# A change to a kernel

A Trainium2 kernel in Tile. Each change is traced through the code before it is run; then its result is given, and at the end why.

## The inputs

From the reference program:

~~~python
D_MODEL = 1024
BATCH = 1
SEQ = 256
DEPTH = 2
GRID_W = 64
CTX_LEN = 256
EPS = 1e-6
ROPE_BASE = 10000.0
N_MOD = 9
N_MOD_CTX_LAST = 5
N_BRANCH = 4
BRANCH_W = 512
FFN_HIDDEN = 2816
MLA_HEADS = 4
MLA_NOPE = 128
MLA_ROPE = 64
MLA_V = 128
MLA_Q_RANK = 256
MLA_KV_RANK = 256
MLA_BLOCK = 128
HY_W = 512
HY_EMB = 33
HY_FILT = 64
HY_SHORT = 3
HY_FAST_PCT = 0.3
HY_SLOW_PCT = 1.5
HY_TARGET = 1e-2
S5_W = 512
S5_H = 16
S5_G = S5_W // S5_H
S5_P = 64
NA_HEADS = 8
NA_DIM = 64
NA_WIN_R = 8
NA_WIN_C = 16
IN_SPLITS = (MLA_KV_RANK, MLA_ROPE, NA_HEADS * NA_DIM, NA_HEADS * NA_DIM, S5_W,
             MLA_Q_RANK, NA_HEADS * NA_DIM, 3 * HY_W, N_BRANCH * D_MODEL)
N_KV_SIDE = 5
N_IN = sum(IN_SPLITS)
N_CTX_COLS = sum(IN_SPLITS[:N_KV_SIDE])
kernel_name = 'hybrid_mla_hyena_s5_natten_block'
~~~

The reference program's inputs, by name, type and shape:

~~~text
x: float32 [1, 256, 1024]
c: float32 [1, 1024]
ctx: float32 [1, 256, 1024]
c_ctx: float32 [1024]
w_mod: float32 [2, 1024, 9216]
b_mod: float32 [2, 9216]
norm_g: float32 [2, 6, 1024]
ffn_w_in: float32 [2, 2, 1024, 5632]
ffn_w_out: float32 [2, 2, 2816, 1024]
w_in: float32 [2, 1024, 8256]
mla_g_q: float32 [2, 256]
mla_g_kv: float32 [2, 256]
mla_w_uq: float32 [2, 256, 4, 192]
mla_w_ukv: float32 [2, 256, 4, 256]
na_rpb: float32 [2, 8, 15, 31]
hy_conv_w: float32 [2, 3, 1536]
hy_conv_b: float32 [2, 1536]
hy_bias: float32 [2, 512]
hy_w1: float32 [2, 33, 64]
hy_b1: float32 [2, 64]
hy_freq1: float32 [2, 64]
hy_w2: float32 [2, 64, 64]
hy_b2: float32 [2, 64]
hy_freq2: float32 [2, 64]
hy_w3: float32 [2, 64, 1024]
s5_lam_re: float32 [2, 2, 32, 64]
s5_lam_im: float32 [2, 2, 32, 64]
s5_log_dt: float32 [2, 2, 32]
s5_b_re: float32 [2, 2, 32, 64, 16]
s5_b_im: float32 [2, 2, 32, 64, 16]
s5_c_re: float32 [2, 2, 32, 16, 64]
s5_c_im: float32 [2, 2, 32, 16, 64]
s5_d: float32 [2, 512]
s5_w_glu: float32 [2, 512, 1024]
s5_b_glu: float32 [2, 1024]
w_branch: float32 [2, 4, 512, 1024]
w_out: float32 [2, 1024, 1024]
~~~

## The kernel

This version passes the check below. Parts that the changes do not touch are left out, as marked.

~~~python
import math
from contextlib import ExitStack
import numpy as np
import concourse.bass as bass
import concourse.tile as tile
from concourse import mybir
from concourse.masks import make_identity
F32 = mybir.dt.float32
F32R = mybir.dt.float32r
BF16 = mybir.dt.bfloat16
AF = mybir.ActivationFunctionType
ALU = mybir.AluOpType
AX = mybir.AxisListType
P = 128
D = 1024
KT = 8
L = 2
NF = 22
NTOK = 512
EPS = 1e-6
EBASE = float(np.float32(np.e))
RMS_D = 32.0
Z_CKV, Z_KR, Z_NK, Z_U, Z_CQ, Z_NQ, Z_HY, Z_GATE = 0, 2, 3, 7, 11, 13, 17, 29
def _rope_swap():
    i = np.arange(64).reshape(2, 2, 16)
    return i[:, ::-1, :].reshape(64)
def _constants():
    f32 = np.float32
# ... lines 29 to 33 left out
    fwd = np.stack([cf, -sf], 0).reshape(2, 2, P, 256).transpose(2, 0, 1, 3)
    inv = np.stack([cf.T, -sf.T], 0).reshape(2, 2, P, 256).transpose(2, 0, 1, 3) / 256.0
# ... lines 36 to 45 left out
    c["decay"] = np.exp(-t01 * deltas).astype(f32).reshape(2, P, 512).transpose(1, 0, 2)
# ... lines 47 to 51 left out
    cos = np.stack([cs, cs], 2).reshape(256, 64).T
    sin = np.stack([-sn, sn], 2).reshape(256, 64).T
# ... lines 54 to 60 left out
    e = np.zeros((4, 32, 16), f32)
    e[:, :16] = np.eye(16)
    c["eye16"] = e.reshape(P, 16)
    return c
NFIN = 6
RAW0 = 16
WPF = 2
OW = 1.0
JB = 8
def layout(i):
    i = {k: np.asarray(v) for k, v in i.items()}
    o = {}
    o["ctx"] = i["ctx"].reshape(2, P, D)
    o["x"] = i["x"].reshape(2, P, D)
# ... lines 75 to 80 stand in the diff
    o["fin"] = i["ffn_w_in"].reshape(L, 2, KT, P, 2, NF, P).transpose(0, 1, 5, 4, 3, 2, 6)
    def outw(w, nk):
        s = w.shape[:-2]
        ns = len(s)
        r = w.reshape(s + (nk, P, 2, 512))
        na = (nk - NFIN) // 2
        a = r[..., : 2 * na, :, :, :].reshape(s + (na, 2, P, 2, 512))
        pre = tuple(range(ns))
        a = a.transpose(pre + (ns + 3, ns, ns + 2, ns + 1, ns + 4))
        b = w.reshape(s + (nk, P, D))[..., nk - NFIN :, :, :]
        return a, b
    o["foa"], o["fob"] = outw(i["ffn_w_out"], NF)
    o["woa"], o["wob"] = outw(i["w_out"], KT)
# ... lines 94 to 100 left out
    o["winf"] = fm.reshape(L, KT, P, 61, P).transpose(0, 3, 2, 1, 4)
    o["winv"] = part(3).reshape(L, 2, 4, P, 2, 256).transpose(0, 4, 1, 3, 2, 5)
    o["gq"] = i["mla_g_q"].reshape(L, 2, P).transpose(0, 2, 1)
    o["gkv"] = i["mla_g_kv"].reshape(L, 2, P).transpose(0, 2, 1)
    uq = i["mla_w_uq"]
    uq = np.concatenate([uq, uq[..., 128 + _rope_swap()]], -1)
    o["wuq"] = uq.reshape(L, 2, P, 2, 2, 256).transpose(0, 3, 2, 1, 4, 5)
    o["wukv"] = i["mla_w_ukv"].reshape(L, 2, P, 2, 2, 256).transpose(0, 3, 2, 1, 4, 5)
# ... lines 109 to 112 left out
    o["rpb"] = i["na_rpb"][:, :, dr, dc].reshape(L, 4, 2, 2, P, 256).transpose(0, 1, 4, 2, 3, 5)
    o["cw"] = i["hy_conv_w"].reshape(L, 3, 12, P).transpose(0, 3, 2, 1)
    o["cb"] = i["hy_conv_b"].reshape(L, 12, P).transpose(0, 2, 1)
    o["hyd"] = i["hy_bias"].reshape(L, 1, 512)
    o["hw1"], o["hw2"], o["hw3"] = i["hy_w1"], i["hy_w2"], i["hy_w3"]
    o["hv"] = np.stack([i["hy_b1"], i["hy_freq1"], i["hy_b2"], i["hy_freq2"]], -1)
    def sp(a):
        return a.reshape(L, 2, 2, 8, 2, 64).transpose(4, 5, 0, 3, 1, 2).reshape(P, 64)
    dt = np.broadcast_to(i["s5_log_dt"][..., None], (L, 2, 32, 64))
    o["s5p"] = np.stack([sp(i["s5_lam_re"]), sp(i["s5_lam_im"]), sp(dt)], 1)
    def bp(a):
        return a.reshape(L, 2, 2, 8, 2, 64, 16).transpose(0, 3, 4, 5, 1, 2, 6)
    def cp(a):
        return a.reshape(L, 2, 2, 8, 2, 16, 64).transpose(0, 3, 4, 6, 1, 2, 5)
    o["s5bc"] = np.stack(
        [bp(i["s5_b_re"]), bp(i["s5_b_im"]), cp(i["s5_c_re"]), cp(i["s5_c_im"])], 4
    ).reshape(L, 8, P, 4, 64)
    d = i["s5_d"].reshape(L, 2, 8, 2, 16)
    d = np.concatenate([d, d], -1)
    o["s5d"] = d.transpose(1, 3, 4, 0, 2).reshape(P, L, 8)
    o["wglu"] = i["s5_w_glu"].reshape(L, 4, P, 2, 4, P).transpose(0, 4, 2, 1, 3, 5)
    o["bglu"] = i["s5_b_glu"].reshape(L, 8, P).transpose(0, 2, 1)
    o["wbr"] = i["w_branch"].reshape(L, 4, 4, P, 4, 256).transpose(0, 1, 4, 3, 2, 5)
    o.update(_constants())
    return {k: np.ascontiguousarray(v) for k, v in o.items()}
def build(tc, A):
    nc = tc.nc
    V, S, G, T = nc.vector, nc.scalar, nc.gpsimd, nc.tensor
    st = ExitStack()
    PS = bass.MemoryType.PSUM
    def pool(stack, name, bufs=1, space=None, side=None):
        if space is None:
            return stack.enter_context(tc.tile_pool(name=name, bufs=bufs, side=side, reuse_waits="tile"))
        return stack.enter_context(tc.tile_pool(name=name, bufs=bufs, space=space))
    def dma(o, i):
        return nc.sync.dma_start(o, i)
    def after(*ins):
        stack = ExitStack()
        for i in ins:
            stack.enter_context(tc.issue_after(i.ins))
        return stack
    with st, tc.manual_schedule(engines={mybir.EngineType.PE}):
        cp = pool(st, "cp")
        hp = pool(st, "hp")
        wp = pool(st, "wp", 3)
        rp = pool(st, "rp", 4)
        sp = pool(st, "sp", 2)
        psa = pool(st, "psa", 4, PS)
        psy = pool(st, "psy", 4, PS)
        dp = pool(st, "dp", 1, bass.MemoryType.DRAM)
        ident = cp.tile([P, P], F32, name="ident")
        make_identity(nc, ident)
        mhalf = cp.tile([P, 4], F32, name="mhalf")
        V.memset(mhalf, -0.5)
        ones = cp.tile([P, 1], F32, name="ones")
# ... lines 168 to 177 left out
        mark = {}
        def wchunk(src, shape, place=None):
            w = rp.tile(shape, F32, tag="raw", name="raw")
            dma(w, src)
            wh = place() if place else wp.tile(shape, F32R, tag="wh", name="wh")
            wl = place() if place else wp.tile(shape, F32R, tag="wl", name="wl")
            mark["wh"] = S.activation(wh, w, AF.Copy)
            mark["wl"] = V.tensor_tensor(wl, w, wh.bitcast(F32), op=ALU.subtract)
            return wh, wl
# ... lines 187 to 192 left out
        def split(hi, lo, src, scale=1.0):
            S.activation(hi, src, AF.Copy, scale=scale)
# ... lines 195 to 198 left out
        def rstd(ss0, ss1, n, w=1):
# ... lines 200 to 205 left out
            mark["pool"] = G.tensor_tensor(r[:, :w], v[:, :w], mhalf[:, :w], op=ALU.pow)
            return r
        md = [cp.tile([P, 2, 72], F32, name=f"md{l}") for l in range(L)]
        ngt = [cp.tile([P, 6, KT], F32, name=f"ng{l}") for l in range(L)]
        bmt = [cp.tile([P, 72], F32, name=f"bm{l}") for l in range(L)]
        for l in range(L):
            dma(ngt[l], A["ng"][l])
            dma(bmt[l], A["bmod"][l])
        def mod_steps(l, js, act, raw=None):
            if callable(act):
                act = act()
            for j in js:
                ss = [1] if l == 1 and j >= 5 else [0, 1]
                for k in range(KT):
                    w = raw() if raw else rp.tile([P, D], F32, tag="raw", name="raw")
# ... lines 221 to 223 left out
                    for s in ss if both else [1]:
# ... lines 225 to 227 left out
                        V.scalar_tensor_tensor(
                            jk, w, 0.5, act[s], op0=ALU.mult, op1=ALU.mult, accum_out=md[l][:, s, c : c + 1]
                        )
                    if not both and (0 in ss or k % 2):
                        s = ss[0]
                        G.tensor_tensor(w, w, act[s], op=ALU.mult)
                        S.activation(w, w, AF.Copy, scale=0.5, accum_out=md[l][:, s, c : c + 1])
                    n = 4 if raw else KT
                    if (k + 1) % n == 0:
                        for s in ss:
                            m = md[l][:, s, c + 1 - n : c + 1]
                            V.tensor_tensor(m, m, bmt[l][:, c + 1 - n : c + 1], op=ALU.add)
                    yield
        def mod_flow(l, js, act, raw=None):
# ... lines 242 to 244 left out
            ws, back = {}, []
            def load(n):
                if n < len(tiles):
                    j, k = tiles[n]
                    ws[n] = raw() if raw else rp.tile([P, D], F32, tag="raw", name="raw")
                    (G.dma_start if raw else dma)(ws[n], A["wmod"][l, j, k])
            def finish():
                while back:
                    back.pop(0)()
            def sums(w, s, c):
                with after(mark["wh"]):
                    S.activation(w, w, AF.Copy, scale=0.5, accum_out=md[l][:, s, c : c + 1])
            def bias(j, ss):
                for s in ss:
                    m = md[l][:, s, j * KT : (j + 1) * KT]
                    V.tensor_tensor(m, m, bmt[l][:, j * KT : (j + 1) * KT], op=ALU.add)
            if raw:
                load(0)
                yield
            for n, (j, k) in enumerate(tiles):
                finish()
                if not raw:
                    load(n)
                c = j * KT + k
                w = ws.pop(n)
                ss = [1] if l == 1 and j >= 5 else [0, 1]
                both = l == 0 and j >= JB
                fast = ss if both else [1]
                slow = [s for s in ss if s not in fast]
                for s in fast:
                    jk = sp.tile([P, D], BF16, tag="sq", name="jk", bufs=1)
                    with after(mark["wl"]):
                        V.scalar_tensor_tensor(
                            jk, w, 0.5, act[s], op0=ALU.mult, op1=ALU.mult, accum_out=md[l][:, s, c : c + 1]
                        )
                for s in slow:
                    G.tensor_tensor(w, w, act[s], op=ALU.mult)
                    back.append(lambda w=w, s=s, c=c: sums(w, s, c))
                if k == KT - 1:
                    back.append(lambda j=j, ss=ss: bias(j, ss))
                if raw:
# ... lines 286 to 291 stand in the diff
        def pre_coeff(l, base, gi, streams):
            a = cp.tile([P, 2, KT], F32, tag="pa", name="pa", bufs=2)
            for s in streams:
                V.scalar_tensor_tensor(
                    a[:, s], md[l][:, s, (base + 1) * KT : (base + 2) * KT], 1.0, ngt[l][:, gi], op0=ALU.add, op1=ALU.mult
                )
                V.tensor_scalar(a[:, s], a[:, s], RMS_D, None, op0=ALU.mult)
            return lambda s, k: (a[:, s, k : k + 1], md[l][:, s, base * KT + k : base * KT + k + 1])
        def gate_rows(l, base, gi, fac, streams):
            gr = cp.tile([P, 2, D], F32, tag="grow", name="grow", bufs=1)
            gc = cp.tile([P, 2, KT], F32, tag="gc", name="gc", bufs=2)
            for s in streams:
                V.scalar_tensor_tensor(
                    gc[:, s], md[l][:, s, (base + 2) * KT : (base + 3) * KT], fac * RMS_D, ngt[l][:, gi], op0=ALU.mult, op1=ALU.mult
                )
            s0, n = streams[0], len(streams)
            ps = psy.tile([P, 512], F32, tag="py", name="psg")
            T.transpose(ps[: n * KT, :P], gc[:, s0:].rearrange("p s k -> p (s k)"), ident)
            gs = sp.tile([P, 512], F32, tag="t", name="gs")[:, :P]
            S.activation(gs[: n * KT], ps[: n * KT, :P], AF.Copy)
            gd = dp.tile([1, 2 * D], F32, tag="gd", name="gd", bufs=2)
            dma(gd[:, : n * D].rearrange("o (k p) -> (o k) p", p=P), gs[: n * KT])
            dma(gr[:, s0:].rearrange("p s d -> p (s d)"), gd[:, : n * D].to_broadcast([P, n * D]))
            return gr
        def new_h():
            hh = hp.tile([P, KT, NTOK], F32R, tag="hh", name="hh")
            hl = hp.tile([P, KT, NTOK], F32R, tag="hl", name="hl")
# ... lines 319 to 322 left out
        def norm_rows(xr, ss):
            r = rstd(ss[:, 0:1], ss[:, 1:2], D)
            xn = [sp.tile([P, 512], F32, tag="xn", name="xn", bufs=4) for _ in range(2)]
            mark["xn"] = V.tensor_scalar(xn[0], xr[:, :512], r[:, :1], None, op0=ALU.mult)
            S.activation(xn[1], xr[:, 512:], AF.Copy, scale=r[:, :1])
            return xn
        def norm_turn(xn, hfs=(0, 1)):
            pts = {}
            for hf in hfs:
                pts[hf] = (psy if hf else psa).tile([P, 512], F32, tag="py" if hf else "pa", name="pt")
# ... lines 333 to 336 left out
        def norm_cols(pts, t, coeff, h, hfs=(0, 1), swap=0):
            s = t // 2
            hh, hl = h
            c = slice(t * P, (t + 1) * P)
            for hf in hfs:
# ... lines 342 to 349 left out
                ks = slice(hf * 4, hf * 4 + 4)
                if hf == swap:
                    V.tensor_copy(hh[:, ks, c], h3)
                else:
                    mark["act"] = S.activation(hh[:, ks, c], h3, AF.Copy)
                mark["dve"] = V.tensor_tensor(hl[:, ks, c], h3, hh[:, ks, c].bitcast(F32), op=ALU.subtract)
        def boundary(m, ys, xr, nxt):
# ... lines 357 to 359 left out
            for d in range(2):
                mark["ssq"] = sumsq(ss, d, ys[d])
                tt.append(sp.tile([P, 512], F32, tag="t", name="tt"))
# ... lines 363 to 365 left out
            for d in range(2):
                dd = slice(d * 512, (d + 1) * 512)
                mark["stt"] = V.scalar_tensor_tensor(xr[:, dd], tt[d], r[:, :1], xr[:, dd], op0=ALU.mult, op1=ALU.add)
# ... lines 369 to 378 left out
            def turn(hfs=(0, 1)):
                if not box:
                    box.append(norm_turn(xn))
                norm_cols(box[0], m, nxt["coeff"], nxt["h"], hfs)
            return turn
        def outproj(lhs, nk, wa, wb, toks, nxt, xpool2, place, step=lambda w: None):
# ... lines 385 to 394 left out
            for d in range(2):
                for m in toks:
                    pl, tg = (psy, "py") if d == 0 else (psa, "pa")
                    ys[m][d] = pl.tile([P, 512], F32, tag=tg, name="y")
                for c in range(na):
                    wh, wl = wchunk(wa[d, c], [P, 2, 512])
                    for j in range(2):
                        for m in toks:
                            om(m, d, 2 * c + j, wh[:, j], wl[:, j])
# ... lines 404 to 406 left out
            for i, m in enumerate(toks):
                xr = (xpool2() if i < 2 else xp).tile([P, D], F32, tag="xr", name="xr", bufs=2)
                dma(xr, nxt["src"][m])
                for d in range(2):
                    dd = slice(d * 512, (d + 1) * 512)
# ... lines 412 to 415 left out
                late.append(boundary(m, ys[m], xr, nxt))
            if nxt["out"] is not None:
                return []
            if len(toks) == 2:
                with after(mark["ssq"], mark["stt"]):
                    late[0]([0])
                with after(mark["xn"]):
# ... lines 423 to 426 left out
        LAT, CTX = slice(256, 512), slice(0, 256)
# ... lines 428 to 435 left out
        def unit(l, i, h, f, ab, cs_all):
            hh, hl = h
            box, done, joint_ = [], {}, [False]
            def run(cs, upto=KT):
                if not box:
                    box.append(wchunk(A["fin"][l, i, f, ab], [P, KT, P]))
                    box.append(None)
# ... lines 443 to 447 left out
                if box[1] is None:
                    box[1] = psa.tile([P, 512], F32, tag="pa", name="pin")
                (wh, wl), ps = box
                mm3(ps[:, c], [(wh[:, k], wl[:, k], hh[:, k, c], hl[:, k, c]) for k in range(k0, upto)], k0 == 0, upto == KT and not (joint and c is LAT))
# ... lines 452 to 455 left out
        def ffn(l, i, h, late, toks, nxt, gp, step, rows, fill, begun=(), xpool2=None):
            g = []
            begun = list(begun)
            cs_all = slice(min(toks) * P, NTOK)
            def new_unit(f, ab):
                return begun.pop(0) if begun else unit(l, i, h, f, ab, cs_all)
            def gate(f, ps):
# ... lines 463 to 468 left out
                g.append((gg[:, 0], gg[:, 1]))
            for f in range(NF):
                u = [new_unit(f, ab) for ab in range(2)]
                if late and f == 0:
                    u2 = [new_unit(1, ab) for ab in range(2)]
                    pss = []
                    def keep(v):
                        def run(cs):
                            ps = v(cs)
                            if cs is CTX:
                                pss.append(ps)
# ... lines 480 to 494 left out
            def lhs(kt, m):
                ms = slice(m * P, (m + 1) * P)
# ... lines 497 to 507 left out
        def act_load():
            a = [xp.tile([P, D], F32, tag="xr", name="act") for _ in range(2)]
            for s in range(2):
                dma(a[s], actd[s].to_broadcast([P, D]))
# ... lines 512 to 516 left out
        def ahead(stack, gp, name, slices):
# ... lines 518 to 521 left out
            gen = s5_tables(E, L - 1, slices, tabd, sds, tq, lambda: psy.tile([P, 512], F32, tag="py", name="pn"))
# ... lines 523 to 533 left out
        def stepper(gens, total, skip=0):
            todo = [g for g, _ in gens]
            rate = sum(c for _, c in gens) / total
            state = {"credit": 0.0, "skip": skip}
            def step(weight):
                if state["skip"]:
                    state["skip"] -= 1
                    return
                state["credit"] += rate * weight
                while todo and state["credit"] > 1e-6:
                    try:
                        next(todo[0])
                        state["credit"] -= 1.0
                    except StopIteration:
                        todo.pop(0)
            return step
        class Gates:
            def __init__(self, stack, name, before=None):
                self.stack, self.name, self.before, self.pools = stack, name, before or {}, []
            def __call__(self, i):
                while len(self.pools) <= i:
                    n = len(self.pools)
                    if n in self.before:
# ... lines 557 to 567 stand in the diff
                V.scalar_tensor_tensor(acf, acg, 1.0, acf, op0=ALU.add, op1=ALU.mult)
                for s in range(2):
                    for hf in range(2):
                        ps = psa.tile([P, 512], F32, tag="pa", name="psr")
                        for j in range(4):
                            T.matmul(
                                ps[:, j * P : (j + 1) * P],
                                lhsT=acf[:, s, hf * 4 + j : hf * 4 + j + 1].to_broadcast([P, P]),
                                rhs=ident,
                                start=True,
                                stop=True,
                            )
                        S.activation(act[s][:, hf * 512 : (hf + 1) * 512], ps, AF.Copy)
                    dma(actd[s], act[s][0:1])
                xs0, xn0, pt0 = {}, {}, {}
                for t in TALL:
                    xs0[t] = tp.tile([P, D], F32, name=f"x0_{t}")
                raw0 = lambda: tp.tile([P, D], F32, tag="raw0", name="raw0", bufs=RAW0)
                ms0 = mod_steps(0, [0], act, raw0)
                pm = [psy.tile([P, 512], F32, tag="py", name="pm1") for _ in range(2)]
                def rows0(t, load=True):
                    if load:
# ... lines 590 to 594 left out
                row = tp.tile([2, D], F32, name="mrow")
                ca = cp.tile([P, 2, KT], F32, tag="pa", name="pa", bufs=2)
                co = lambda s, k: (ca[:, s, k : k + 1], md[0][:, s, k : k + 1])
                h = new_h()
                begun = [unit(0, 0, h, f, ab, slice(0, NTOK)) for f, ab in ((0, 0), (0, 1), (1, 0))]
                late = []
                def ctx_cols(t):
                    norm_cols(norm_turn(xn0[t], [0]), t, co, h, [0])
                    late.append(lambda: norm_cols(norm_turn(xn0[t], [1]), t, co, h, [1], t % 2))
# ... lines 604 to 614 left out
                for hf in range(2):
                    hs = slice(hf * 512, (hf + 1) * 512)
                    kc = slice(KT + hf * 4, KT + hf * 4 + 4)
                    for q in range(4):
                        next(ms0)
                        w = raw0()
                        mark["sp"] = dma(w, A["wm1"][hf, q])
                        for k in range(2):
                            T.matmul(
                                pm[hf][0:2],
                                lhsT=acf[:, :, 2 * q + k],
# ... lines 626 to 637 left out
                    S.activation(row[:, hs], pm[hf][0:2], AF.Copy, scale=0.5)
                    for f in START[4] if hf else ():
                        f()
                    pmt = psy.tile([P, 512], F32, tag="py", name="pmt")
                    for k in range(4):
                        T.transpose(pmt[:, 2 * k : 2 * k + 2], row[:, hs][:, k * P : (k + 1) * P], ident[:2, :2])
                    pmv = pmt[:, :8].rearrange("p (k s) -> p s k", s=2)
                    for s in (1, 0):
                        V.tensor_tensor(md[0][:, s, kc], pmv[:, s], bmt[0][:, kc], op=ALU.add)
                        V.scalar_tensor_tensor(
                            ca[:, s, hf * 4 : hf * 4 + 4], md[0][:, s, kc], 1.0, ngt[0][:, 0, hf * 4 : hf * 4 + 4], op0=ALU.add, op1=ALU.mult
                        )
                        V.tensor_scalar(ca[:, s, hf * 4 : hf * 4 + 4], ca[:, s, hf * 4 : hf * 4 + 4], RMS_D, None, op0=ALU.mult)
                    for t in TLAT:
                        norm_cols(pt0[t], t, co, h, [hf], t % 2)
                for f in START[5]:
# ... lines 654 to 659 stand in the diff
                with tc.high_priority(offset=-300), after(mark["sp"], mark["pool"], mark["dve"]):
                    setup_s5(tc, A, s5d, tp5, dma, cmul)
            gp(1)
            hs = ExitStack()
            hyp = hs.enter_context(tc.tile_pool(name="hym", bufs=1, reuse_waits="tile"))
            def close_hy():
                for _ in hyg:
                    pass
                hs.close()
            gp.before[2] = close_hy
            hyg = hyena_filters(tc, A, hyp, psy, Hd, dma, cp, sp, rp, split)
            def fill0():
                nxt.update(src=xsrc, out=None, keep=TALL, coeff=pre_coeff(0, 3, 2, [0, 1]), h=new_h())
            acts = []
            def acts0():
                if not acts:
# ... lines 676 to 682 stand in the diff
                half[0] += 1
                if half[0] % 2 == 0:
                    with after(mark["sp"], mark["dve"]):
                        next(hyg, None)
            late = ffn(0, 0, h, late, TALL, nxt, gp, step0, lambda: gate_rows(0, 0, 1, 0.5, [0, 1]), fill0, begun)
            h = nxt["h"]
        E = dict(locals())
        for l in range(L):
            last = l == L - 1
            toks = TLAT if last else TALL
            streams = [1] if last else [0, 1]
            nx = dict(src=xd, out=None, keep=toks)
            late = mixer(E, l, h, late, toks, streams, nx)
            h = nx["h"]
            with ExitStack() as fs:
                gp = Gates(fs, f"B{l}")
# ... lines 699 to 701 left out
                else:
# ... lines 703 to 705 left out
                    x1, raw1 = mod_ring(fs, "mrB")
# ... lines 707 to 710 left out
                    st1 = stepper([(mod_flow(0, [8], act1, raw1), 10), (mod_flow(1, [0, 1, 2], act1, raw1), 26)], 48, 4)
                    tg1 = ahead(fs, gp, "s5p", range(0, 3))
# ... lines 713 to 717 left out
            if not last:
                with ExitStack() as fs:
                    gp = Gates(fs, "C")
# ... lines 721 to 723 left out
                    x2, raw2 = mod_ring(fs, "mrC")
                    st2 = stepper([(mod_flow(1, [3, 4, 5, 6, 7, 8], act_load, raw2), 50)], 54, 4)
                    tg2 = ahead(fs, gp, "s5q", range(3, 8))
# ... lines 727 to 736 left out
    V.tensor_scalar(q, q, 0.25, None, op0=ALU.mult)
    V.tensor_tensor(z, q, q, op=ALU.mult)
# ... lines 739 to 741 left out
        V.scalar_tensor_tensor(s, s, k, z, op0=ALU.add, op1=ALU.mult)
    V.scalar_tensor_tensor(s, s, 1.0, q, op0=ALU.add, op1=ALU.mult)
    V.tensor_scalar(c, z, -1.0 / 3628800.0, None, op0=ALU.mult)
    for k in (1.0 / 40320.0, -1.0 / 720.0, 1.0 / 24.0, -0.5):
        V.scalar_tensor_tensor(c, c, k, z, op0=ALU.add, op1=ALU.mult)
    for _ in range(2):
        V.tensor_tensor(z, s, s, op=ALU.mult)
        V.scalar_tensor_tensor(s, c, 1.0, s, op0=ALU.add, op1=ALU.mult)
        V.tensor_scalar(s, s, 2.0, None, op0=ALU.mult)
        V.tensor_scalar(c, z, -2.0, None, op0=ALU.mult)
def reduce2pi(V, n, r, ang):
# ... lines 753 to 755 left out
    c2 = float(np.float32(np.round((two_pi - c1) * 2.0**20) / 2.0**20))
    c3 = float(np.float32(two_pi - c1 - c2))
    V.tensor_scalar(n, ang, float(np.float32(1.0 / two_pi)), magic, op0=ALU.mult, op1=ALU.add)
# ... lines 759 to 762 left out
def hyena_filters(tc, A, hp, psy, Hd, dma, cp, sp, rp, split):
    nc = tc.nc
    V, S, T = nc.vector, nc.scalar, nc.tensor
    zft = hp.tile([33, 256], F32, name="zft")
    dma(zft, A["zft"])
    raw = rp.tile([P, D], F32, tag="raw", name="raw")
    dma(raw, A["dftf"].rearrange("p a b k -> p (a b k)"))
    dft = cp.tile([P, 2, D], F32R, tag="grow", name="dft0", bufs=1)
    split(dft[:, 0], dft[:, 1], raw)
    dft = dft.rearrange("p w (a b k) -> p w a b k", a=2, b=2)
    dec = hp.tile([P, 2, 512], F32, name="dec0")
    dma(dec, A["decay"])
    for l in range(L):
        hv = hp.tile([64, 4], F32, tag="hv", name="hv")
        dma(hv, A["hv"][l])
        w1 = hp.tile([33, 64], F32, tag="w1", name="w1")
        dma(w1, A["hw1"][l])
        w2 = hp.tile([64, 64], F32, tag="w2", name="w2")
        dma(w2, A["hw2"][l])
        raw = rp.tile([P, D], F32, tag="raw", name="raw")
        dma(raw[0:64], A["hw3"][l])
        w3 = hp.tile([P, D], F32R, tag="w3", name="w3")
        w3l = hp.tile([P, D], F32R, tag="w3l", name="w3l")
        nc.gpsimd.memset(w3l[64:128].bitcast(F32), 0.0)
        for r in (slice(0, 64), slice(64, 128)):
            S.activation(w3[r], raw[0:64], AF.Copy)
        V.tensor_tensor(w3l[0:64], raw[0:64], w3[0:64].bitcast(F32), op=ALU.subtract)
        hyd = hp.tile([1, 512], F32, tag="hyd", name="hyd")
# ... lines 791 to 794 left out
        for i, w in enumerate((w1, w2)):
            ps = psy.tile([P, 512], F32, tag="py", name="psm")
            T.matmul(ps[:64, :256], lhsT=w, rhs=cur, start=True, stop=True)
            a = hp.tile([64, 256], F32, tag="a", name="a")
            n = hp.tile([64, 256], F32, tag="n", name="n")
# ... lines 800 to 804 left out
            cur = hp.tile([64, 256], F32, tag="cur", name="cur")
# ... lines 806 to 808 left out
        c2 = hp.tile([P, 256], F32R, tag="c2", name="c2")
        S.activation(c2[0:64], cur, AF.Copy)
        V.tensor_tensor(c2[64:128], cur, c2[0:64].bitcast(F32), op=ALU.subtract)
        fsd = []
        for nt in range(2):
            f12 = []
            for j in range(2):
                ps = psy.tile([P, 512], F32, tag="py", name="psm")
                c = slice(nt * P, (nt + 1) * P)
                js = slice(j * 512, (j + 1) * 512)
                T.matmul(ps, lhsT=c2[:, c], rhs=w3[:, js], start=True, stop=False)
                T.matmul(ps, lhsT=c2[:, c], rhs=w3l[:, js], start=False, stop=True)
                f = hp.tile([P, 512], F32, tag="f12", name="f12", bufs=2)
                V.tensor_tensor(f, ps, dec[:, nt], op=ALU.mult)
# ... lines 823 to 829 stand in the diff
                hi = hp.tile([P, 512], F32R, tag="sh", name="sh", bufs=4)
                lw = sp.tile([P, 512], F32R, tag="xn", name="sl", bufs=4)
                split(hi, lw, su)
                pair.append((hi, lw))
            fsd.append(pair)
            yield
        yield
        for ri in range(2):
            for kt in range(2):
                ps = psy.tile([P, 512], F32, tag="py", name="psm")
                for nt in range(2):
                    c = slice(kt * P, (kt + 1) * P)
                    for i, (a, b) in enumerate(((0, 0), (0, 1), (1, 0))):
# ... lines 843 to 849 left out
                H = hp.tile([P, 512], F32, tag="f12", name="H", bufs=2)
                S.activation(H, ps, AF.Copy)
# ... lines 852 to 861 left out
def setup_s5(tc, A, s5d, tp, dma, cmul):
    nc = tc.nc
    V, S, G = nc.vector, nc.scalar, nc.gpsimd
    C = L * 32
    tab = tp.tile([P, C, S5_TAB], F32, name="s5tab")
    t5 = s5_views(tab)
    kr, ki, r8 = (t5[k] for k in ("kr", "ki", "r8"))
    pw = [tp.tile([P, C, 9], F32, name=f"s5pw{i}") for i in range(2)]
    tl = lambda n: tp.tile([P, C], F32, name="s5s_" + n)
    prm = tp.tile([P, 3, C], F32, name="s5s_prm")
# ... lines 872 to 879 left out
    V.tensor_tensor(a, re, dt, op=ALU.mult)
    V.tensor_tensor(b, im, dt, op=ALU.mult)
# ... lines 882 to 884 left out
    sincos(V, tp, "s5", [P, C], b, sn, cm)
    lr, li, l1 = (tl(n) for n in ("lr", "li", "l1"))
    V.tensor_tensor(li, er, sn, op=ALU.mult)
    V.tensor_tensor(l1, er, cm, op=ALU.mult)
    V.tensor_tensor(lr, l1, er, op=ALU.add)
    V.tensor_scalar(t, er, -1.0, None, op0=ALU.add)
    V.tensor_tensor(l1, l1, t, op=ALU.add)
    den = tl("den")
    V.tensor_tensor(den, re, re, op=ALU.mult)
    V.tensor_tensor(t, im, im, op=ALU.mult)
    V.tensor_tensor(den, den, t, op=ALU.add)
    V.reciprocal(den, den)
    V.tensor_tensor(t, l1, re, op=ALU.mult)
    V.tensor_tensor(u, li, im, op=ALU.mult)
    V.tensor_tensor(t, t, u, op=ALU.add)
    V.tensor_tensor(kr, t, den, op=ALU.mult)
    V.tensor_tensor(t, li, re, op=ALU.mult)
    V.tensor_tensor(u, l1, im, op=ALU.mult)
    V.tensor_tensor(t, t, u, op=ALU.subtract)
    V.tensor_tensor(ki, t, den, op=ALU.mult)
    V.tensor_tensor(r8, er, er, op=ALU.mult)
    V.tensor_tensor(r8, r8, r8, op=ALU.mult)
    V.tensor_tensor(r8, r8, r8, op=ALU.mult)
    def powers(tr, ti, zr, zi, n):
# ... lines 909 to 912 left out
        tmp = tp.tile([P, C, 4], F32, tag="s5pt", name="s5pt")
        cr, ci = zr, zi
        for w in (2, 4, 8):
            nr = tp.tile([P, C], F32, tag="s5nr", name="s5nr", bufs=2)
            ni = tp.tile([P, C], F32, tag="s5ni", name="s5ni", bufs=2)
            cmul(G, nr, ni, cr, ci, cr, ci, tmp[:, :, 0])
            cr, ci = nr, ni
            if w < 8:
                bc = lambda x: x.unsqueeze(2).to_broadcast([P, C, w])
# ... lines 922 to 944 left out
    V.tensor_scalar(one_s, cm, 1.0, None, op0=ALU.add)
    cr, ci = one_s, sn
    for _ in range(3):
        nr = tp.tile([P, C], F32, tag="s5nr", name="s5nr", bufs=2)
        ni = tp.tile([P, C], F32, tag="s5ni", name="s5ni", bufs=2)
# ... lines 950 to 979 left out
def s5_tables(E, l, slices, tabd, sds, tp, py):
    A, cmul, ident = E["A"], E["cmul"], E["ident"]
    nc = E["tc"].nc
    V, S, G, T = nc.vector, nc.scalar, nc.gpsimd, nc.tensor
    dma = G.dma_start
    d5 = tp.tile([P, L, 8], F32, name="d5t")
    dma(d5, A["s5d"])
    eye = tp.tile([P, 16], F32, name="eyet")
    dma(eye, A["eye16"])
    bk = lambda t, n: t.unsqueeze(3).to_broadcast([P, 4, n, 16])
    bh = lambda t, n: t.unsqueeze(2).to_broadcast([P, 4, n, 16])
    b8 = lambda t: t.unsqueeze(3).to_broadcast([P, 4, 8, 8])
    b1 = lambda t: t.unsqueeze(2).to_broadcast([P, 4, 8, 8])
    scratch = lambda: E["sp"].tile([P, 512], F32, tag="t", name="t4")
    sync = nc.sync.dma_start
    def first(sl):
        s5t = tp.tile([P, 4, S5_TAB], F32, tag="s5t", name="s5t")
        sync(s5t, E["s5d"][l][:, sl * 4 : sl * 4 + 4])
        prm = tp.tile([P, 5, 4, 16], F32, tag="prm", name="prm")
# ... lines 999 to 1002 left out
    def toeplitz(sl):
        tz = tp.tile([P, 4, P], F32, tag="tz", name="tz")
# ... lines 1005 to 1012 left out
    for i, sl in enumerate(slices):
        late[0]()
        rin = tp.tile([P, S5_IN], F32, tag="rin", name="rin")
        vvt = tp.tile([P, 1152], F32, tag="vvt", name="vvt")
# ... lines 1017 to 1019 left out
        tmp = tp.tile([P, 4, 9, 16], F32, tag="tmp", name="tmp")
        bbt = tp.tile([P, 144], F32, tag="bb", name="bb")
        G.memset(bbt[:, 128:144], 0.0)
        bb = bbt[:, 0:128].rearrange("p (r x h) -> p r x h", r=2, x=4)
        h16 = lambda t: t.unsqueeze(2).to_broadcast([P, 4, 16])
# ... lines 1025 to 1033 left out
        for d in range(2):
            S.activation(
                dec[:, d], s5["r8"][:, 2 * d : 2 * d + 2].unsqueeze(1).unsqueeze(3).to_broadcast([P, 2, 2, 64]), AF.Copy
# ... lines 1037 to 1044 left out
        wt = tp.tile([P, 2, 4, 8, 16], F32, tag="wt", name="wt")
        wr, wi, br_, bi = bk(s5["wr"], 8), bk(s5["wi"], 8), bh(bb[:, 0], 8), bh(bb[:, 1], 8)
        for part in range(2):
# ... lines 1048 to 1051 left out
            with E["after"](E["mark"]["wl"]):
# ... lines 1053 to 1057 left out
        for ri in range(2):
            ps = py()
            for x in range(4):
                T.transpose(ps[:, x * P : (x + 1) * P], wt[:, ri, x], ident)
            S.activation(o["W"][:, ri], ps, AF.Copy)
        S.dma_start(tabd[0][:, sl], rin)
        pk = py()
        for d in range(2):
            for ri in range(2):
                for q in range(4):
                    e, g2 = q // 2, q % 2
                    rows = slice(g2 * 64, g2 * 64 + 64)
# ... lines 1070 to 1077 left out
        strip = tp.tile([P, 240], F32, tag="strip", name="strip")
        S.activation(strip[:, 0:128], pk[:, 128:256], AF.Copy)
        S.activation(strip[:, 128:240], pk[:, 16:128], AF.Copy)
# ... lines 1081 to 1085 left out
        late = [
            lambda sl=sl, strip=strip: strips(sl, strip),
            lambda sl=sl, box=box: box.append(toeplitz(sl)),
# ... lines 1089 to 1099 left out
        self.gen, self.at, self.cond, self.done = gen, 0.0, None, False
# ... lines 1101 to 1107 left out
        while not all(x.done for x in lanes):
# ... lines 1109 to 1119 left out
def mixer(E, l, h, late, toks, streams, nx):
    tc, A = E["tc"], E["A"]
    nc = tc.nc
    V, S, G, T = nc.vector, nc.scalar, nc.gpsimd, nc.tensor
    pool, dma = E["pool"], E["dma"]
    cp, sp, dp, psa, psy = E["cp"], E["sp"], E["dp"], E["psa"], E["psy"]
# ... lines 1126 to 1129 left out
    NA = slice(lo, NTOK)
    FULL = slice(0, NTOK)
# ... lines 1132 to 1134 left out
    def pa():
        return psa.tile([P, 512], F32, tag="pa", name="pm")
    def py():
        return psy.tile([P, 512], F32, tag="py", name="pn")
    def zunit(ti, full=False):
        box = []
        def run(cs=None):
            if not box:
                box.append(wchunk(A["winf"][l, ti], [P, KT, P]))
                box.append(pa())
# ... lines 1145 to 1159 left out
    def zfine(ti, cs):
        W = wchunk(A["winf"][l, ti], [P, KT, P])
        ps = pa()
# ... lines 1163 to 1165 left out
    with ms:
# ... lines 1167 to 1175 left out
        def gates_early(n):
            for j in range(KT):
# ... lines 1178 to 1180 left out
                early.append(tg)
                yield UNIT / 4 * nf, 0
        def merge(n, br, post=lambda j: None):
            for jp in range(4):
                tgs = []
                for jj in range(2):
                    if early and n == 2:
                        tgs.append(early[jp * 2 + jj])
# ... lines 1189 to 1192 left out
                    tgs.append(tg[:, NA])
                    yield UNIT / 4 * nf, 0
                wb = wchunk(A["wbr"][l, n, jp], [P, 4, 256])
                for jj in range(2):
                    j, tg = jp * 2 + jj, tgs[jj]
                    pp = pa()
                    js = slice(jj * P, (jj + 1) * P)
# ... lines 1200 to 1215 left out
        def fill_lane():
            udv = ud.rearrange("(s h) g c -> g h s c", h=16)
            for q in range(4):
                ps = yield from zfine(Z_U + q, FULL)
                u = sp.tile([P, 8, 64], F32, tag="t", name="u")
                S.activation(u, ps.rearrange("p (c s) -> p s c", s=8), AF.Copy)
# ... lines 1222 to 1235 left out
        def softmax(ps, nk, pool_, tag, bufs=2):
# ... lines 1237 to 1245 left out
        def turned(pr, nk, pool_):
            pt = py()
# ... lines 1248 to 1250 left out
            S.activation(ptS[:, :nk], pt[:, :nk], AF.Copy)
            return ptS
        with ExitStack() as as_:
# ... lines 1254 to 1265 left out
            def roped(ps, cs, scale):
                o = sp.tile([P, NTOK], F32, tag="t", name="ro")
                if cs.start == 0:
                    S.activation(o[0:64, 0:256], ps[0:64, 0:256], AF.Copy, scale=scale)
# ... lines 1270 to 1274 left out
            def stacked(o, hq, src, cs, scale=1.0):
                a, b = (slice(0, 64), slice(64, 128))[:: -1 if hq else 1]
                S.activation(o[a, cs], src, AF.Copy, scale=scale)
                V.scalar_tensor_tensor(o[b, cs], src, scale, o[a, cs].bitcast(F32), op0=ALU.mult, op1=ALU.subtract)
            def squares(pss, cs):
                ck, sqs = [], []
                for ps in pss:
                    c = ap.tile([P, NTOK], F32, tag="pts", name="ck", bufs=2)
                    S.activation(c[:, cs], ps[:, cs], AF.Copy)
                    q = sp.tile([P, NTOK], F32, tag="h3", name="t")
                    S.activation(q[:, cs], ps[:, cs], AF.Square)
                    ck.append(c)
                    sqs.append(q)
                return ck, sqs
            def sums(sqs, t0):
                pss = py()
# ... lines 1291 to 1294 left out
                S.activation(sv[:, t0:4], pss[:, t0:4], AF.Copy)
                return rstd(sv[:, t0:4], None, 256, 4 - t0)
            def normed(ck, r, t0, gvec):
                cs = slice(t0 * P, NTOK)
                prb = py()
                for t in range(t0, 4):
                    T.matmul(
                        prb[:, t * P : (t + 1) * P],
                        lhsT=r[:, t - t0 : t - t0 + 1].to_broadcast([P, P]),
# ... lines 1304 to 1308 left out
                for i in range(2):
# ... lines 1310 to 1312 left out
                    res.append((hi, lw))
                return res
            gt = E["cp"].tile([P, 2, D], F32R, tag="grow", name="grow", bufs=1).rearrange("p a (b c) -> p (a b) c", b=2)
            krd, krl, qs = gt[:, 0], gt[:, 1], gt[:, 2:4]
            first = []
            def keep(v):
                def run(cs):
                    ps = v(cs)
                    if cs is E["CTX"]:
                        first.append(ps)
                        if len(first) == 2:
                            first.extend(squares(first, FULL))
                        if len(first) == 5:
                            kr = roped(ps, FULL, 1.0)
                            for o in (slice(0, 64), slice(64, 128)):
                                S.activation(krd[o], kr, AF.Copy)
# ... lines 1329 to 1331 left out
            def mla():
# ... lines 1333 to 1345 left out
                for hp_ in range(2):
# ... lines 1347 to 1349 left out
                    for hq in range(2):
                        ps = pa()
                        mm3(ps, [(wkv[0][:, k, hq, 0:128], wkv[1][:, k, hq, 0:128], ckvn[k][0], ckvn[k][1]) for k in range(2)])
                        kn.append([ap.tile([P, NTOK], F32R, tag="kn", name="kn", bufs=4) for _ in range(2)])
                        split(*kn[hq], ps)
                        yield UNIT / 4, 0
                    for hq in range(2):
                        for part in range(2):
# ... lines 1358 to 1363 left out
                            if part == 0:
                                qn.append([sp.tile([P, NTOK], F32R, tag="xn", name="qn", bufs=4) for _ in range(2)])
# ... lines 1366 to 1532 left out
        with ExitStack() as hs:
            yp = pool(hs, f"yp{l}")
            dfts = []
            for name in ("dftf", "dfti"):
                raw = E["rp"].tile([P, D], F32, tag="raw", name="raw")
# ... lines 1538 to 1563 left out
            sT = [
                yp.tile([P, 4, 512], F32R, name="sT"),
                E["cp"].tile([P, 2, D], F32R, tag="grow", name="sTl", bufs=1).rearrange("p a (b c) -> p (a b) c", b=2),
            ]
            x0 = []
            def hy_in():
                t0 = lo // P
                def turn(i, v):
                    ps = py()
                    for t in sorted(toks):
                        T.transpose(ps[:, t * P : (t + 1) * P], v[:, t * P : (t + 1) * P], ident)
                    c = slice(i * P, (i + 1) * P)
                    split(sT[0][:, t0:4, c], sT[1][:, t0:4, c], ps[:, NA].rearrange("p (t c) -> p t c", c=P))
# ... lines 1577 to 1677 left out
    tc, A, dp, dma, cmul = E["tc"], E["A"], E["dp"], E["dma"], E["cmul"]
    sp, ident, wchunk, mm3, split = E["sp"], E["ident"], E["wchunk"], E["mm3"], E["split"]
    nc = tc.nc
    V, S, G, T = nc.vector, nc.scalar, nc.gpsimd, nc.tensor
# ... lines 1682 to 1693 left out
    V.tensor_scalar(bgh, bgh, 0.5, None, op0=ALU.mult)
# ... lines 1695 to 1795 left out
        at = lambda ri, x: (x // 2) * 256 + ri * 128 + (x % 2) * 64
# ... lines 1797 to 1813 left out
        V.tensor_tensor(xq, xq, tv, op=ALU.add)
# ... lines 1815 to 1978 left out
    A = {}
    for name, a in arrays.items():
        A[name] = nc.dram_tensor(name, a.shape, mybir.dt.from_np(a.dtype), kind="ExternalInput").ap()
# ... lines 1982 to 1986 left out
~~~

## The check

Each version is built for the chip and then run in the instruction-level simulator with its race detector on. The run must end, and the outputs must be finite and agree with the reference within bounds. A version can fail by a data race, a semaphore race, a deadlock, NaN or inf, wrong values, a read of memory that it has not written, or a refusal by the build. The simulator fills memory that was never written with NaN and refuses most reads of bytes that still belong to an earlier tile. Tile gives a tile its slot at its first write; tiles of one tag take their slots in the order in which the code first writes them, while other ready work may be reordered; a deadlock over slots is found when the kernel is built. The race detector takes semaphore waits and drains, with what follows from them, as order. Queue order serves between TensorE's matmuls and transposes, except in the row-tile case below; on another engine it does not order a compute instruction's write after an earlier compute instruction's read, whatever the distance. It also counts as data races, when nothing orders them, two engines on one PSUM bank and 32-partition quadrant, reads included; two matmuls from different row tiles of one tiling mode into one bank and quadrant; and two Pool instructions in which different Q7 cores both read or both write the same 16 partitions, the cores being counted from each operand's start partition. A wait on an engine's compute instruction covers its earlier compute instructions. Most reads of SBUF or PSUM bytes last written under another tensor's name are refused, padding included.

## Change 1, to the kernel above

~~~diff
--- before.py
+++ after.py
@@ -75,6 +75,12 @@
     o["cc"] = np.stack([i["c_ctx"], i["c"][0]])
     o["wmod"] = i["w_mod"].reshape(L, D, 9, KT, P).transpose(0, 2, 3, 4, 1)
     o["wm1"] = i["w_mod"][0, :, D : 2 * D].reshape(4, 2, P, 2, 512).transpose(3, 0, 2, 1, 4).reshape(2, 4, P, D)
+    o["wmn"] = i["w_mod"][0, :, 5 * D : 8 * D].reshape(KT, P, 3, D).transpose(2, 0, 1, 3)
+    sel = np.zeros((P, 8), np.float32)
+    for q in range(4):
+        for s in range(2):
+            sel[32 * q + s, q * 2 + s] = 0.5
+    o["sel"] = sel
     o["ccf"] = o["cc"].reshape(2, KT, P).transpose(2, 0, 1)
     o["bmod"] = i["b_mod"].reshape(L, 72, P).transpose(0, 2, 1)
     o["ng"] = i["norm_g"].reshape(L, 6, KT, P).transpose(0, 3, 1, 2)
@@ -286,6 +292,54 @@
                     load(n + 1)
                 yield
             finish()
+        def mod_pe(tp):
+            sel = tp.tile([P, 8], F32, name="sel")
+            dma(sel, A["sel"])
+            acw = tp.tile([P, KT, 16, 2], F32, name="acw")
+            S.activation(acw, acf.rearrange("p s k -> p k s").unsqueeze(2).to_broadcast([P, KT, 16, 2]), AF.Copy)
+            acw = acw.rearrange("p k i s -> p k (i s)")
+            ws = {}
+            def load(n):
+                if n < 3 * KT:
+                    ws[n] = rp.tile([P, D], F32, tag="raw", name="raw")
+                    dma(ws[n], A["wmn"][n // KT, n % KT])
+            def turn(j, row):
+                pmt = psa.tile([P, 512], F32, tag="pa", name="pmt")
+                for b in range(2):
+                    T.matmul(pmt[:, 8 * b : 8 * b + 8], lhsT=row[:, b * P : (b + 1) * P], rhs=sel, start=True, stop=True)
+                jc = slice((5 + j) * KT, (6 + j) * KT)
+                for s in range(2):
+                    V.tensor_tensor(
+                        md[0][:, s, jc].rearrange("p (c b) -> p c b", b=2),
+                        pmt[:, 0:16].rearrange("p (b c s) -> p s c b", b=2, s=2)[:, s],
+                        bmt[0][:, jc].rearrange("p (c b) -> p c b", b=2),
+                        op=ALU.add,
+                    )
+            load(0)
+            yield
+            back = []
+            for n in range(3 * KT):
+                j, k = n // KT, n % KT
+                load(n + 1)
+                w = ws.pop(n)
+                if k == 0:
+                    if back:
+                        turn(*back.pop())
+                    row = tp.tile([P, 256], F32, tag="mrow", name="mrow")
+                ps = psa.tile([P, 512], F32, tag="pa", name="psm")[:, :256]
+                for c in range(4):
+                    T.matmul(
+                        ps[32 * c : 32 * c + 32], lhsT=acw[:, k], rhs=w[:, c * 256 : (c + 1) * 256], start=True, stop=True
+                    )
+                with after(mark["wl"]):
+                    if k == 0:
+                        V.tensor_copy(row, ps)
+                    else:
+                        V.tensor_tensor(row, row, ps, op=ALU.add)
+                if k == KT - 1:
+                    back.append((j, row))
+                yield
+            turn(*back.pop())
         def mod_ring(stack, name):
             q = pool(stack, name)
             return lambda: q, lambda: q.tile([P, D], F32, tag="xr", name="mraw", bufs=2)
@@ -557,11 +611,11 @@
                         self.before[n]()
                     self.pools.append(pool(self.stack, f"gp{self.name}{n}"))
                 return self.pools[i]
+        acf = cp.tile([P, 2, KT], F32, name="acf")
         with ExitStack() as fs:
             with ExitStack() as s0:
                 tp = pool(s0, "start")
                 act = [tp.tile([P, D], F32, name=f"act{s}") for s in range(2)]
-                acf = tp.tile([P, 2, KT], F32, name="acf")
                 dma(acf, A["ccf"])
                 acg = tp.tile([P, 2, KT], F32, name="acg")
                 S.activation(acg, acf, AF.Tanh, scale=0.5)
@@ -654,6 +708,7 @@
                     f()
             nxt = {}
             gp = Gates(fs, "A")
+            mq = pool(fs, "mq")
             gp(0)
             with ExitStack() as s1:
                 tp5 = pool(s1, "s5s")
@@ -676,7 +731,7 @@
                     with after(mark["sp"]):
                         acts.extend(act_load())
                 return acts
-            st0 = stepper([(mod_flow(0, [2, 3, 4, 5, 6, 7], acts0), 49)], 50, 10)
+            st0 = stepper([(mod_flow(0, [2, 3, 4], acts0), 25), (mod_pe(mq), 26)], 46, 4)
             half = [0]
             def step0(w):
                 st0(w)
@@ -823,7 +878,7 @@
                 f12.append(f)
             pair = []
             for op in (ALU.add, ALU.subtract):
-                su = hp.tile([P, 512], F32, tag="su", name="su", bufs=1)
+                su = sp.tile([P, 512], F32, tag="t", name="su")
                 V.tensor_tensor(su, f12[0], f12[1], op=op)
                 if nt == 0 and op == ALU.add:
                     V.tensor_tensor(su[0:1], su[0:1], hyd, op=ALU.add)
~~~

### Trace

1. Hunks in order.
 - `layout`: adds `o["wmn"]`, shape (3, 8, 128, 1024), and `o["sel"]`, shape (128, 8).
 - `mod_pe`: new generator. It uses `rp` tag "raw", PSUM pool `psa` tag "pa", tiles `sel`, `acw`, `mrow` in the pool passed in, and `md[0]` chunks 5 to 7.
 - `acf`: moves from pool "start" to `cp`.
 - `mq`: new pool in `fs`, ahead of `gp(0)`.
 - Stepper: `mod_flow` keeps j = 2, 3, 4; `mod_pe` follows; total 46, skip 4.
 - Hyena `su`: leaves `hp` (bufs 1) for `sp` tag "t" (bufs 2).

2. Does `wmn` match the contraction? `reshape(KT, P, 3, D).transpose(2, 0, 1, 3)` gives `wmn[j, k][p, n]` = w_mod[0, k*128+p, (5+j)*1024+n]. `ccf` is [p, s, k], so `acf[p, s, k]` belongs to input k*128+p. The two agree. All eight k are summed into `row`: a copy at k = 0, adds for k = 1 to 7.

3. Is `acw` right? The source view has steps k:1, i:0, s:8, and the output is [P, 8, 16, 2]. Folded, `acw[:, k]` is [128, 32] with column 2i+s holding stream s. All 32 columns are written, so every output partition of a quadrant is defined and the zeros of `sel` multiply finite numbers, not NaN.

4. Matmul legality. For c = 0 the output is partitions 0:32, for c = 3 partitions 96:128, with K = 128 and 32 stationary columns. The Trainium skill's TensorE page places column tiles at output starts 0/32/64/96. The moving operand has 256 fp32 columns and the output is 1 KiB, inside a bank. Stationary and moving operands are both F32. Whether four-way column tiling is barred for fp32 the Trainium skill does not say; no printed rule refuses it.

5. Do the four `start=True` matmuls harm each other? The PSUM page limits the clearing to the bank in the quadrants written, so each c clears only its own 32 partitions. All four span the same 128 rows, so no two row tiles meet in the bank. In `turn`, b = 0 writes columns 0:8 and b = 1 writes 8:16. The second clears bits across the bank but leaves the first's finished data, and nothing accumulates afterwards.

6. Indices of `turn`. The output at column 8b+2q+s is 0.5 * row[32q+s, b*128+m]. That is feature q*256+b*128+m, chunk 2q+b. The view `"p (b c s) -> p s c b"` reads 8b+2c+s, and `md` viewed as `(c b)` writes chunk 2c+b. The bias uses the same view at `(5 + j) * KT`. `acf` carries twice the activation (`acg + 1` times `acf`), which the 0.5 cancels, as elsewhere. j = 0, 1, 2 land in chunk groups 5, 6, 7. VectorE has one PSUM input here, which is legal.

7. Is `row` reused safely? `mrow` has one slot. At n = 8, `turn(*back.pop())` is traced before the new `row` is first written, so its reader is known. The last `turn` is after the loop, reached only if the generator is run to its end.

8. Is it run to its end, and early enough? Rate is 51/46 = 1.109. `mod_flow` yields 24 times and `mod_pe` 1 + 24, so 49 nexts cost credit and the two StopIterations cost none. With weight 1, after m = 44 counted calls credit is 48.78, so 49 nexts are done; at m = 45 the last `turn` runs, on call 49. The old stepper had 48 yields at 0.98 with skip 10, and its final `finish()` needed m = 49, call 59. The passing code therefore makes about 59 such calls, so 49 is reached if the weights are 1. The calls themselves are in left-out lines.

9. Can `mod_pe` meet the four `psa` slots held by `outproj`? At d = 1 the lines `(psa, "pa")` take one slot for each of four `toks` until `boundary`, so a `mod_pe` tile traced there would deadlock. `outproj` has na = (22-6)/2 = 8 chunks per d. With 44 unit calls and 16 chunk calls, 60 in all, consistent with the old 10 + 50, call 49 is the fifth chunk of d = 0, where the held slots are `psy`. The margin is about three calls. The call sites are omitted, but the printed constants point to the d = 0 half.

10. In the unit loop, does `psa` suffice? One pin is held for the gate while `mod_pe` takes one or two tiles and a `pmt`. Each of these is released by VectorE instructions already traced, so a later pin can wait for them. `after(mark["wl"])` names an earlier traced instruction whose own slot needs reach only earlier matmuls. No backward edge appears.

11. Ring "raw": `load(n + 1)` holds one slot across one step, and the rest go to `wchunk` and hyena. The held tile's readers are PE matmuls at the next step, fed by ACT and DVE work traced earlier. With four slots no cycle closes.

12. Are consumers of `md[0]` still behind the producers? `fill0` reads groups 3 and 4, `gate_rows` reads group 2. Group 4's bias runs at the end of `mod_flow`, near call 26 (m = 22, credit 24.4) instead of about call 35 before. Groups 5, 6, 7 serve later work. All move earlier or stay inside the `ffn`.

13. `acf` life: written by the DMA and VectorE in the start block, read by `acw`'s ACTIVATE long after `s0` closes. `acf = cp.tile(...)` keeps it live.

14. `su` in `sp` "t": the whole [P, 512] is written by `V.tensor_tensor(su, f12[0], f12[1], op=op)` before the row fix and `split`. Its release depends on `split`, which waits on the "sh" and "xn" slots as before. Two slots rotate in code order with other short-lived tiles, and none of the printed "t" users waits on a later hyena step.

15. Space: `mq` adds 32 + 1024 + 1024 bytes and `cp` 64, against 2048 removed from "hym". While "hym" lives growth is about 96 bytes; elsewhere with `mq` open about 2.1 KiB. The total cannot be formed from the printed lines.

16. Weighing: arithmetic, layout, quadrant clearing and lifetimes close. The riskiest access is `mod_pe`'s `psa` tile beside `outproj`'s four held ones, closed by `stepper(..., 46, 4)` ending in the d = 0 half. What remains is unseen call sites, space, and fp32 column tiles. The forecast is a pass.

Verdict before the run: it passes the check (chance of passing: 75 in 100).

### Result

The version passed the check. It also gave the right result on a Trainium2 chip.

## Why change 1 passed

A near version deadlocked:

~~~text
DeadlockException: Deadlock detected!
Tile psm_2873 (needed by I-2874, InstMatmult from kernel.py::331) is waiting for a slot of tag 'py' of pool 'psy' (bufs=4); all of that tag's slots are held by y_2837, y_2838, y_2839, y_2840.
Tile raw_2955 (needed by I-2956, InstDMACopy from kernel.py::154) is waiting for a slot of tag 'raw' (without tag= or offset=, a tile's tag is its name) of pool 'rp' (bufs=4); all of that tag's slots are held by raw_2822, raw_2871, raw_2909, raw_2947.
If the tiles on a line above must be live at the same time, raise bufs= for their tag or give some of them another tag.
  line 2038, in kernel: with tile.TileContext(nc, schedule_with_timeline_sim=True) as tc:
~~~

From that version to this one:

~~~diff
--- before.py
+++ after.py
@@ -305,5 +305,5 @@
                     dma(ws[n], A["wmn"][n // KT, n % KT])
             def turn(j, row):
-                pmt = psy.tile([P, 512], F32, tag="py", name="pmt")
+                pmt = psa.tile([P, 512], F32, tag="pa", name="pmt")
                 for b in range(2):
                     T.matmul(pmt[:, 8 * b : 8 * b + 8], lhsT=row[:, b * P : (b + 1) * P], rhs=sel, start=True, stop=True)
@@ -327,5 +327,5 @@
                         turn(*back.pop())
                     row = tp.tile([P, 256], F32, tag="mrow", name="mrow")
-                ps = psy.tile([P, 512], F32, tag="py", name="psm")[:, :256]
+                ps = psa.tile([P, 512], F32, tag="pa", name="psm")[:, :256]
                 for c in range(4):
                     T.matmul(
@@ -732,5 +732,5 @@
                         acts.extend(act_load())
                 return acts
-            st0 = stepper([(mod_flow(0, [2, 3, 4], acts0), 25), (mod_pe(mq), 26)], 46, 10)
+            st0 = stepper([(mod_flow(0, [2, 3, 4], acts0), 25), (mod_pe(mq), 26)], 46, 4)
             half = [0]
             def step0(w):
~~~

The place most likely to break is the PSUM slot that `mod_pe` takes while `outproj` is accumulating. The near version took `psm` from `psy`. In the d = 0 half `outproj` writes four `y` tiles with `(psy, "py")`, one per token block, and keeps them until `boundary`. The message names that state: `psm_2873`, wanted by the `InstMatmult` of `mod_pe`, waits for tag 'py', held by y_2837 to y_2840. The four tiles need later chunk matmuls. TensorE is under `manual_schedule`, so those stand behind the blocked one; likely the waiting `raw_2955` is the same stall seen from the weight ring.

The passing version takes `psm` and `pmt` from `psa`. That pool is not held by `y` in the d = 0 half, but is in d = 1, where the code picks `(psa, "pa")`. So `mod_pe` must also end before d = 1. If every call has weight 1, `stepper(..., 46, 4)` does this: 51/46 per call gives 49 nexts by counted call 44 and the last `turn` at 45, call 49 with the skip. With 44 unit calls and 8 chunk calls, if each has weight 1, d = 0 ends at call 52. Skip 10 would end at 55, inside d = 1; `psa` with skip 10 was not run.

The message agrees with the deciding rule, that a slot stays taken until its tile's last access: it lists all four 'py' slots as held by `y`.

The trace in hindsight. The forecast was right. Step 9 decided it: it placed `mod_pe` against the four held accumulators, saw that `psa` is the dangerous pool only in the d = 1 half, and ended the stepper at call 49 of the 52 before it. The step calls stand in left-out lines, so steps 8 to 10 rest on inferred weights and on 44 unit plus 16 chunk calls; the near message confirms that, with skip 10, `mod_pe` does run while the d = 0 `y` tiles are held. The pass settles the space left open in step 15 and the builder's acceptance of the fp32 column tiles of step 4; the chip run settles those tiles on hardware in this kernel.

To carry over. When interleaved background work takes PSUM tiles, find which pool each foreground phase holds to its end, and count the scheduler's calls to see in which phase the last background tile falls; here changing pools only moves the start of the forbidden phase, from d = 0 to d = 1.
